# Conditioned transformer step with linear attention, DFT mixing and gated feed-forward

A Trainium2 kernel in Tile, and a series of changes to it. Each change is traced through the code, then its result is given.

The kernel keeps 384 tokens as 16 feature blocks of 128 partitions and runs five phases: modulation with normalisation, gated linear attention, a DFT branch, the output projection, and the feed-forward. An fp32 weight tile of a projection arrives by DMA in `raw`, and `split` turns it into a high half (`ACT.copy`) and a low half (a subtraction), so `gemm` makes three matmul passes per block. Generators such as `ada_rest` are stepped between projections to fill gaps. PSUM is divided into `psm` with three slots and `pss` with five, a bank each, and a tile waits for a slot until an earlier tile of its tag has had its last access. The compute engines' queues follow the order of the code, and data dependences between engines are tracked by Tile.

## The inputs

The reference program's inputs, by name, type and shape:

~~~text
x_prompt: float32 [1, 128, 2048]
x_sample: float32 [1, 256, 2048]
state_gla_fwd: float32 [1, 1, 4, 128, 256]
state_gla_bwd: float32 [1, 1, 4, 128, 256]
c: float32 [1, 2048]
c_ctx: float32 [2048]
w_ada: float32 [1, 2048, 12288]
b_ada: float32 [1, 12288]
norm_pre_mix: float32 [1, 2048]
norm_post_mix: float32 [1, 2048]
norm_pre_ffn: float32 [1, 2048]
norm_post_ffn: float32 [1, 2048]
w_in: float32 [1, 2048, 4128]
w_a2_fwd: float32 [1, 16, 512]
b_a_fwd: float32 [1, 512]
w_a2_bwd: float32 [1, 16, 512]
b_a_bwd: float32 [1, 512]
gla_out_norm: float32 [1, 4, 256]
w_br_gla: float32 [1, 1024, 2048]
w_br_four: float32 [1, 1024, 2048]
w_gate: float32 [1, 2048, 4096]
b_gate: float32 [1, 4096]
w_out: float32 [1, 2048, 2048]
w_ffn_gate: float32 [1, 2048, 5632]
w_ffn_up: float32 [1, 2048, 5632]
w_ffn_down: float32 [1, 5632, 2048]
~~~

## The kernel

This version passes the check below. Parts that the changes do not touch are left out, as marked.

~~~python
import math
from contextlib import ExitStack
import numpy as np
import concourse.bass as bass
import concourse.tile as tile
from concourse import mybir
from concourse._compat import with_exitstack
from concourse.masks import make_identity
F32 = mybir.dt.float32
F32R = mybir.dt.float32r
U32 = mybir.dt.uint32
AF = mybir.ActivationFunctionType
ALU = mybir.AluOpType
PSUM = bass.MemoryType.PSUM
DRAM = bass.MemoryType.DRAM
ENG = mybir.EngineType
P = 128
D = 2048
KT = D // P
TC = 128
TL = 256
T = TC + TL
CH = 64
NH = 4
DK = 128
DV = 256
TAU = 16.0
EPS = 1e-6
FF = 5632
FT = FF // P
FC = 4
NFC = FT // FC
G = 1024
XU = 2
GD = 256
C_TRI = 0
C_MASK = 512
C_SELS = 640
C_SELR = C_SELS + 2
C_SEL32 = C_SELR + 64
C_CR = C_SEL32 + 32
C_CT = C_CR + 129 + 128 + 129
C_LT = C_CT + 2 * TC
NC = C_LT + 2 * 2 * TL
def _constants():
# ... lines 46 to 68 left out
    for base, n in ((C_CT, TC), (C_LT, TL)):
# ... lines 70 to 74 left out
        for k, m in enumerate((np.cos(ang) * sc, np.sin(ang) * sc)):
            c[:, base + k * w : base + (k + 1) * w] = m.reshape(kk, P, n).transpose(1, 0, 2).reshape(P, w)
    return c
@with_exitstack
def tile_step(ctx: ExitStack, tc: tile.TileContext, a, o):
    nc = tc.nc
    PE, ACT, DVE, POOL, SP = nc.tensor, nc.scalar, nc.vector, nc.gpsimd, nc.sync
    ctx.enter_context(nc.allow_non_contiguous_dma(reason="small column loads"))
    const = ctx.enter_context(tc.tile_pool(name="const", bufs=1))
    actp = ctx.enter_context(tc.tile_pool(name="actp", bufs=1))
    wp = ctx.enter_context(tc.tile_pool(name="wp", bufs=4))
    dram = ctx.enter_context(tc.tile_pool(name="dram", bufs=1, space=DRAM))
    cond = const.tile([P, KT, 2], F32, name="cond")
    SP.dma_start(cond, a["cond"])
    spad = const.tile([P, KT, 32], F32, name="spad")
    POOL.memset(spad, 0.0)
    eps_t = const.tile([P, 1], F32, name="eps_t")
    ones = const.tile([P, P], F32, name="ones")
    POOL.memset(eps_t, EPS)
    POOL.memset(ones, 1.0)
    ident = const.tile([P, P], F32, name="ident")
    make_identity(nc, ident)
    cols = const.tile([P, 6, KT], F32, name="cols_b")
    norms = const.tile([P, 4, KT], F32, name="norms")
    bgate = const.tile([P, 32], F32, name="bgate")
    gnorm = const.tile([P, 8], F32, name="gnorm")
    mods = const.tile([P, 6, KT, 2], F32, name="mods")
    bsc1 = const.tile([P, 2, KT], F32, name="bsc1")
    msx = const.tile([P, 3], F32, name="msx")
    sel32 = const.tile([P, 32], F32, name="sel32")
    selr = const.tile([P, 64], F32, name="selr")
    tmp1 = const.tile([P, 1], F32, name="tmp1")
    ctx.enter_context(tc.manual_schedule(engines={ENG.PE, ENG.Activation, ENG.DVE, ENG.Pool}))
    segs = ((0, TC, 0), (TC, T, 1))
    def alloc_A():
        return tuple(actp.tile([P, KT, T], F32R, tag=f"A_{n}", name=f"A_{n}") for n in ("hi", "lo"))
    def alloc_r(t, name):
        return tuple(actp.tile([P, 8, T], F32R, tag=f"{t}_{n}", name=f"{name}_{n}") for n in ("hi", "lo"))
    def halves(t):
        tl = [actp.tile([P, 8, T], F32, tag=f"{t}_{n}", name=f"{t}{n}") for n in ("hi", "lo")]
        return lambda k: tl[k // 8][:, k % 8, :], tl
    def two(w, i):
        return [w[i, 0], w[i, 1]]
    srcs = [a["w_v"][k] for k in range(KT)]
    for i in range(XU, 8):
# ... lines 120 to 124 left out
    LEAD = 7
# ... lines 126 to 133 left out
    HEAD = 3
# ... lines 135 to 141 left out
    def ffn_srcs(kind, c, j):
        if kind == "d":
            return [a["w_d"][c, j]]
        return two(a["w_" + kind], c * FC + j)
    first = [ffn_srcs(*u) for u in ffn_order[:HEAD]]
    srcs += [f[g] for g in range(2) for f in first]
# ... lines 148 to 151 left out
    def load(raw=None):
        src = next(srcs, None)
        if src is not None:
            if raw is None:
                raw = wp.tile([P, G], F32, tag="raw", name="raw", bufs=2)
            SP.dma_start(raw, src)
            raws.append(raw)
    def split(at=None, eng=DVE):
        if raws:
            raw = raws.pop(0)
            hi, lo = (
                p.tile([P, G], F32R, tag=t, name=n, bufs=b)
                for n, (p, t, b) in zip(("whi", "wlo"), at or ((wp, "whi", 4), (wp, "wlo", 4)))
            )
            ACT.copy(hi, raw)
            eng.tensor_sub(lo, raw, hi.bitcast(F32))
            ready.append((hi, lo))
    def push(at=None, eng=DVE):
        load()
        split(at, eng)
    def take():
        return ready.pop(0)
    def grab():
        w = take()
        push()
        return w
    def step(side):
        if side is not None:
            next(side, None)
    def gemm(dst, w, x, kts, n=P, n0=0, k0=0, first=True, last=True):
        for k in range(kts):
            for j, (wi, xi) in enumerate(((0, 0), (0, 1), (1, 0))):
                PE.matmul(
                    dst, w[wi][:, k * n + n0 : k * n + n0 + P], x[xi][:, k0 + k, :],
                    start=first and k == 0 and j == 0, stop=last and k == kts - 1 and j == 2,
                )
    def proj(pool, x, dst, side=None):
        p = pool.tile([P, T], F32, tag="mm", name="pmm")
        for g in range(2):
            gemm(p, grab(), x, 8, k0=8 * g, first=g == 0, last=g == 1)
            if g:
                dst(p)
            step(side)
    def paced(gen, rate):
        due = 0.0
        while True:
            due += rate[0]
            while due >= 1.0:
                due -= 1.0
                if next(gen, 1) is not None:
                    return
            yield
    def split_act(hi, lo, src):
        ACT.copy(hi, src)
        DVE.tensor_sub(lo, src, hi.bitcast(F32))
    def tok_sum(dst, *src):
        for t in range(3):
            for n, s in enumerate(src):
                PE.matmul(
                    dst[:, t : t + 1], s[:, t * P : (t + 1) * P], ones[:, 0:1],
                    start=n == 0, stop=n == len(src) - 1,
                )
    def warm(dst, n):
        for _ in range(n):
            PE.matmul(dst, ones, spad.rearrange("p a b -> p (a b)")[:, 0:T], start=True, stop=True)
    def rsqrt(dst, src, scale):
        ACT.activation(dst, src, AF.Sqrt, bias=eps_t[:, 0:1], scale=scale)
        DVE.reciprocal(dst, dst)
    def rows(pool, dst, r, bufs=2):
        dg = pool.tile([P, T], F32, tag="sq", name="diag", bufs=bufs)
        for t in range(3):
            DVE.tensor_scalar_mul(dg[:, t * P : (t + 1) * P], ident, r[:, t : t + 1])
        PE.matmul(dst, ones, dg, start=True, stop=True)
    hT = alloc_A()
    vrow = actp.tile([P, 3, 1024], F32, tag="B_hi", name="vrow")
    psm = ctx.enter_context(tc.tile_pool(name="psm", bufs=3, space=PSUM))
    pss = ctx.enter_context(tc.tile_pool(name="pss", bufs=5, space=PSUM))
    with ExitStack() as s:
        pa = s.enter_context(tc.tile_pool(name="pa", bufs=1))
        pb = s.enter_context(tc.tile_pool(name="pb", bufs=2))
        slabs = {}
        def load_slab(kb):
            slabs[kb] = [pb.tile([P, KT // 2, 256], F32, tag="slab", name="slab", bufs=5) for _ in range(2)]
            for n, sl in enumerate(slabs[kb]):
                SP.dma_start(sl, a["w_ada1"][kb, :, n * (KT // 2) : (n + 1) * (KT // 2), :])
        xraw = {}
        def load_w(kb):
            load()
            xraw[kb] = pb.tile([P, XU * P], F32, tag="xraw", name="xraw", bufs=2)
            SP.dma_start(xraw[kb], a["w_x"][kb])
        def split_w(kb):
            split()
            hi, lo = (wp.tile([P, G], F32R, tag=n, name=n, bufs=4) for n in ("whi", "wlo"))
            hi, lo = hi[:, 0 : XU * P], lo[:, 0 : XU * P]
            raw = xraw.pop(kb)
            ACT.copy(hi, raw)
            DVE.tensor_sub(lo, raw, hi.bitcast(F32))
            return take(), (hi, lo)
        xn, xnt = halves("C")
        for q in range(4):
# ... lines 252 to 256 left out
        cst = pa.tile([P, 2], F32, name="cstA")
# ... lines 258 to 262 left out
        wlr = pa.tile([P, KT, 32], F32, name="wlr")
# ... lines 264 to 268 left out
        scr = actp.tile([P, 8, T], F32, tag="B_lo", name="scr")
        pv = [psm.tile([P, 512], F32, tag="mm", name="pv") for _ in range(3)]
        pv += [pss.tile([P, 512], F32, tag="side", name="pv") for _ in range(3)]
        pgm = pss.tile([P, 512], F32, tag="side", name="pgm")
        pgv, pmod = pgm[:, 0:256], pgm[:, 256:272]
        px = pss.tile([P, T], F32, tag="side", name="px")
        def gemv(kb, ks=range(KT)):
            slab = slabs[kb]
            for k in ks:
                q = 32 * (k % 4)
                PE.matmul(
                    pgv[q : q + 32, :], spad[:, k, :], slab[k // (KT // 2)][:, k % (KT // 2), :],
                    start=k < 4, stop=k >= KT - 4,
                )
        def passes(w):
            return ((0, w[0]), (0, w[1]), (1, w[0]))
        def vprod(kb, w, parts, ts=range(3)):
            js = passes(w)
# ... lines 287 to 291 left out
            for j, t, g in order:
                x_, w_ = js[j]
                PE.matmul(
                    pv[2 * t + g], hT[x_][:, kb, t * P : (t + 1) * P], w_[:, g * 512 : (g + 1) * 512],
                    start=kb == 0 and j == 0, stop=kb == KT - 1 and j == 2,
                )
        xacc = [pa.tile([P, T], F32, name=f"xacc{u}") for u in range(XU)]
        lracc = pa.tile([P, T], F32, name="lracc")
        def flush(acc, first, dst=None):
            if first:
                DVE.tensor_copy(acc, px)
            else:
                DVE.tensor_add(dst if dst is not None else acc, acc, px)
        def xprod(u, kb, w):
            def mm():
                for j, (x_, w_) in enumerate(passes(w)):
                    PE.matmul(px, w_[:, u * P : (u + 1) * P], hT[x_][:, kb, :], start=j == 0, stop=j == 2)
            return mm, lambda dst=None: flush(xacc[u], kb == 0, dst)
        def lrprod(kb):
            def mm():
                for q in range(4):
                    PE.matmul(
                        px[32 * q : 32 * q + 32, :], wlr[:, kb + q, :], scr[:, (kb + q) % 8, :], start=True, stop=True,
                    )
            return mm, lambda dst=None: flush(lracc, kb == 0, dst)
        ACT.activation(spad[:, :, 0:2], cond, AF.Silu)
        ACT.activation(tmp1, eps_t, AF.Sqrt)
        qs = [pa.tile([P, T], F32, name=f"qsA{n}") for n in range(2)]
        for k in range(KT):
            sq = qs[k] if k < 2 else scr[:, 4 + k % 4, :]
            ACT.activation(sq, xn(k), AF.Square)
            if k >= 2:
                DVE.tensor_add(qs[k % 2], qs[k % 2], sq)
        DVE.tensor_scalar_add(bsc1[:, 0, :], cols[:, 1, :], 1.0)
        DVE.tensor_scalar_add(bsc1[:, 1, :], cols[:, 4, :], 1.0)
        warm(px, 10)
        tok_sum(pmod[:, 8:11], *qs)
        gemv(0, range(KT // 2))
        DVE.tensor_scalar_mul(msx, pmod[:, 8:11], 1.0 / D)
        r0 = pa.tile([P, 3], F32, name="r0")
        rsqrt(r0, msx, 1.0)
        rows(pb, px, r0, 1)
        rstd = pa.tile([P, T], F32, name="rstdA")
        ACT.copy(rstd, px)
        prev = None
        for kb in range(KT):
            if kb and kb + 1 < KT:
                load_slab(kb + 1)
                load_w(kb + 1)
            gemv(kb, range(0 if kb else KT // 2, KT))
            todo = []
            if kb and kb % 4 == 0:
                todo.append(lrprod(kb - 4))
            if kb:
# ... lines 346 to 348 left out
            def pe_x(n):
                if todo[n]:
                    todo[n][0]()
# ... lines 352 to 356 left out
            ev = pb.tile([P, 256], F32, tag="ev", name="ev")
# ... lines 358 to 362 left out
            for m in range(2):
                PE.matmul(
                    pm[:, 2 * m : 2 * m + 2], ev[:, m * P : (m + 1) * P], cst[:, 0:2], start=True, stop=True,
                )
            pe_x(1)
            DVE.tensor_scalar(
                mods[:, 1, kb, :], pm[:, 2:4], bsc1[:, 0, kb : kb + 1], norms[:, 0, kb : kb + 1],
                op0=ALU.add, op1=ALU.mult,
            )
            DVE.tensor_scalar_add(mods[:, 0, kb, :], pm[:, 0:2], cols[:, 0, kb : kb + 1])
            for lo, hi, c in segs:
                DVE.tensor_scalar(
                    hf[:, lo:hi], hf[:, lo:hi], mods[:, 1, kb, c : c + 1], mods[:, 0, kb, c : c + 1],
                    op0=ALU.mult, op1=ALU.add,
                )
            flushes[1]()
# ... lines 379 to 389 left out
        cgt = actp.tile([P, 8, T], F32, tag="C_lo", name="cg")
# ... lines 391 to 395 left out
        lrflush(cgt[:, 6, :])
        push()
        qk = actp.tile([P, 8, T], F32, tag="B_lo", name="qk")
        for t in range(3):
            vprod(KT - 1, prev[0], range(3), (t,))
            if t < XU:
                mm, fl = xprod(t, KT - 1, prev[1])
                mm()
                fl(qk[:, t, :])
            ACT.copy(vrow[:, t, 0:512], pv[2 * t])
            DVE.tensor_copy(vrow[:, t, 512:1024], pv[2 * t + 1])
            if t:
                push()
    adap = ctx.enter_context(tc.tile_pool(name="adap", bufs=1))
    def ada_rest(todo):
        for m in todo:
            for half in range(2):
                acc = adap.tile([P, 2, 1024], F32, tag="adacc", name="adacc")
                for k in range(KT):
                    w = adap.tile([P, 1024], F32, tag="adaw", name="adaw", bufs=2)
                    SP.dma_start(w, a["w_ada"][m - 2, half, k])
                    for c in range(2):
                        if k == 0:
                            DVE.tensor_scalar_mul(acc[:, c, :], w, spad[:, k, c : c + 1])
                        else:
                            DVE.scalar_tensor_tensor(
                                acc[:, c, :], w, spad[:, k, c : c + 1], acc[:, c, :], op0=ALU.mult, op1=ALU.add,
                            )
                    yield
                yield
                pr = pss.tile([P, 256], F32, tag="side", name="pr")
                for c in range(2):
                    for j in range(4):
                        PE.matmul(
                            pr[32 * j : 32 * j + 32, :], selr[:, 32 * c : 32 * c + 32],
                            acc[:, c, j * 256 : (j + 1) * 256], start=c == 0, stop=c == 1,
                        )
                ev = adap.tile([P, 256], F32, tag="adev", name="adev")
                ACT.copy(ev, pr)
                yield
                pt = pss.tile([P, 2, P], F32, tag="side", name="ptm")
# ... lines 437 to 447 left out
    gates_d = dram.tile([32, P, T], F32, name="gates_d")
    qT, kT = qk[:, 0:4, :], qk[:, 4:8, :]
    on = actp.tile([P, 3, 1024], F32, tag="C_hi", name="on")
# ... lines 451 to 454 left out
    with ExitStack() as s:
        pg = s.enter_context(tc.tile_pool(name="pg", bufs=1))
        tri = pg.tile([P, 512], F32R, name="tri")
        mask = pg.tile([P, 2, CH], U32, name="mask")
        ss = pg.tile([P, 3, 4], F32, name="ss")
        def hf(c):
            return slice(64 * (c % 2), 64 * (c % 2) + 64)
        def chunks(x):
            return x.rearrange("p (t c i) -> p t c i", t=3, c=2)
        def gla():
            for h in range(NH):
                kr = pss.tile([P, 3, P], F32, tag="side", name="kr")
                for t in range(3):
                    PE.transpose(kr[:, t, :], kT[:, h, t * P : (t + 1) * P], ident)
                krs = pg.tile([P, 3, P], F32, tag="krs", name="krs")
                ACT.copy(krs, kr)
                att = pg.tile([P, 3, P], F32, tag="att", name="att")
                POOL.memset(att, 0.0)
                s0 = []
                for d in range(2):
                    s0.append(pg.tile([P, DV], F32, tag=f"s0{d}", name="s0"))
# ... lines 476 to 479 left out
                for d in range(2):
                    z = pss.tile([P, 3, P], F32, tag="side", name="z")
# ... lines 482 to 486 left out
                    la = pg.tile([P, 3, P], F32, tag=f"la{d}", name="la")
# ... lines 488 to 491 left out
                    lah = pg.tile([P, 3, P], F32R, tag=f"lah{d}", name="lah")
                    lal = pg.tile([P, 3, P], F32R, tag=f"lal{d}", name="lal")
# ... lines 494 to 497 left out
                for d in range(2):
                    lah, lal = lasplit[d]
                    bT = pss.tile([P, T], F32, tag="side", name="bT")
# ... lines 501 to 506 left out
                    sx = pss.tile([P, 2, P], F32, tag="side", name="sx")
# ... lines 508 to 511 left out
                    eb = pg.tile([P, T], F32, tag=f"eb{d}", name="eb")
                    ACT.activation(eb, bT, AF.Exp)
                    ki = pg.tile([P, T], F32, tag=f"ki{d}", name="ki")
                    ACT.activation(ki, bT, AF.Exp, scale=-1.0)
                    ko = pg.tile([P, 2, P], F32, tag=f"ko{d}", name="ko")
                    ACT.activation(ko, sx, AF.Exp)
                    qi = pg.tile([P, T], F32, tag=f"qi{d}", name="qi")
# ... lines 519 to 523 left out
                    kc = pg.tile([P, 3, CH], F32, tag=f"kc{d}", name="kc")
                    DVE.tensor_mul(kc, chunks(ki)[:, :, d, :], tot.to_broadcast([P, 3, CH]))
                    dc = pg.tile([P, 1], F32, tag=f"dc{d}", name="dc")
# ... lines 527 to 535 left out
                for d in range(2):
                    qi, ki = qin[d], kin[d]
                    at = pss.tile([P, 3, CH], F32, tag="side", name="at")
# ... lines 539 to 547 left out
                    else:
                        am = pg.tile([P, 3, CH], F32, tag="am", name="am")
# ... lines 550 to 555 left out
                cr = pss.tile([P, 3, CH], F32, tag="side", name="cr")
# ... lines 557 to 568 left out
                S = {}
                for d in range(2):
                    for n in range(2):
                        t = n * (1 + d)
                        dl = pss.tile([P, DV], F32, tag="side", name="dl")
                        PE.matmul(dl, kout[d][:, n, :], vrow[:, t, h * DV : (h + 1) * DV], start=True, stop=True)
                        new = pg.tile([P, DV], F32, tag=f"S{d}{n}", name="S")
# ... lines 576 to 584 left out
                for t in range(3):
                    po = pss.tile([P, DV], F32, tag="side", name="po")
# ... lines 587 to 592 left out
                    junk = pg.tile([P, DV], F32, tag="junk", name="junk")
                    ACT.activation(junk, po, AF.Square, accum_out=ss[:, t, h : h + 1])
                    yield
            rs = pg.tile([P, 3, 4], F32, name="rs")
# ... lines 597 to 603 left out
        def keep(t, i):
            return lambda p: ACT.copy(t[:, i, :], p)
        for i in range(XU, 4):
            proj(psm, hT, keep(qT, i), ada)
        plr = pss.tile([P, T], F32, tag="side", name="plr")
# ... lines 609 to 617 left out
        def side():
            while True:
                next(gl, None)
                next(ada, None)
                yield
        sd = side()
        rate[0] = 0.8
        for i in range(32):
            def gate(p, i=i):
                g = pg.tile([P, T], F32, tag="gz", name="gz", bufs=2)
                ACT.activation(g, p, AF.Identity, bias=bgate[:, i : i + 1])
                SP.dma_start(gates_d[i], g)
# ... lines 630 to 634 left out
        for i in range(8):
            def gcol(p, i=i):
                pt = pss.tile([P, T], F32, tag="side", name="pt")
                for t in range(3):
                    PE.transpose(pt[:, t * P : (t + 1) * P], on[:, t, i * P : (i + 1) * P], ident)
                g = pg.tile([P, T], F32, tag="eb0", name="gs")
                ACT.activation(g, p, AF.Silu)
                og = pg.tile([P, T], F32, tag="eb1", name="og")
                DVE.scalar_tensor_tensor(og, g, gnorm[:, i : i + 1], pt, op0=ALU.mult, op1=ALU.mult)
                split_act(oT[0][:, i, :], oT[1][:, i, :], og)
            proj(psm, hT, gcol, ada)
    fT = alloc_r("C", "f")
    with ExitStack() as s:
        pc = s.enter_context(tc.tile_pool(name="pc", bufs=1))
        b0 = C_CR
        cd = pc.tile([P, NC - b0], F32, name="cd")
        SP.dma_start(cd, a["consts"][:, b0:NC])
        fs = {}
        nyq = pc.tile([P, 3, 4, 32], F32, name="nyq")
        POOL.memset(nyq, 0.0)
        done, fo_a = [0], []
        def dft():
            xcs = {}
            def left(dst, stat, m, q0=None):
                for lat, base, n in ((0, C_CT - b0, TC), (1, C_LT - b0, TL)):
                    kk = n // P
                    for k in range(kk):
                        c0 = base + m * kk * n + k * n
                        PE.matmul(
                            dst[:, TC * lat : TC * lat + n], stat(lat + k), cd[:, c0 : c0 + n],
                            start=k == 0, stop=k == kk - 1,
                        )
            for g in range(4):
# ... lines 668 to 670 left out
                xc = pc.tile([P, 3, 2, 2, P], F32, tag="xc", name="xc")
                for t in range(3):
                    px = pss.tile([P, 257], F32, tag="side", name="px")
                    ts = slice(t * P, (t + 1) * P)
                    e, d = fs[g][:, 0, ts], fs[g][:, 1, ts]
                    PE.matmul(px[:, 129:257], d, cd[:, 129:257], start=True, stop=True)
                    PE.matmul(px[:, 0:129], e, cd[:, 0:129], start=True, stop=False)
                    PE.matmul(
                        px[:, 0:129], fs[g][0:1, 1, ts], cd[0:1, 257:386], start=False, stop=True,
                    )
                    for m, c0 in enumerate((0, 129)):
                        ACT.copy(xc[:, t, m], px[:, c0 : c0 + P].unsqueeze(1).to_broadcast([P, 2, P]))
                    ACT.copy(nyq[:, t, g, 0:1], px[:, 128:129])
                yield
                off = (P - 32 * g) % P
                pp = pss.tile([P, T], F32, tag="side", name="pp")
                pq = pss.tile([P, T], F32, tag="side", name="pq")
# ... lines 688 to 690 left out
                sq = pc.tile([P, T], F32, tag="fsin", name="fsin")
                ACT.copy(sq, pq)
                for i, op in ((0, DVE.tensor_sub), (1, DVE.tensor_add)):
                    f = pc.tile([P, T], F32, tag=f"ft{i}", name="ft")
# ... lines 695 to 697 left out
            pn = pss.tile([P, T], F32, tag="side", name="pn")
# ... lines 699 to 711 left out
        def side():
            while True:
                next(df, None)
                next(ada, None)
                yield
        sd = side()
        for i in range(8):
            def fo(p, i=i):
                if i % 2 == 0:
                    fo_a.append(pc.tile([P, T], F32, tag="fa", name="fa"))
                    ACT.copy(fo_a[-1], p)
                else:
                    f = fs[i // 2] = pc.tile([P, 2, T], F32, tag="fs", name="fs", bufs=2)
                    DVE.tensor_add(f[:, 0, :], fo_a[-1], p)
                    DVE.tensor_sub(f[:, 1, :], fo_a[-1], p)
                    done[0] = i + 1
            proj(psm, hT, fo, sd)
        gates = {}
        gorder = iter(branch_order)
        def gate_of():
            b = next(gorder, None)
            if b is not None:
                g = pc.tile([P, T], F32, tag="gate", name="gate", bufs=4)
                SP.dma_start(g, gates_d[b[1] + (16 if b[0] == "b" else 0)])
                ACT.activation(g, g, AF.Sigmoid)
                gates[b] = g
# ... lines 738 to 742 left out
        for n, (b, i) in enumerate(branch_order):
# ... lines 744 to 748 left out
            p = psm.tile([P, T], F32, tag="mm", name="pmm")
            gemm(p, grab(), oT if b == "a" else fT, 8)
            g = gates.pop((b, i))
            if b == "a":
                mA[i] = pc.tile([P, T], F32, tag="mA", name="mA", bufs=8)
                DVE.tensor_mul(mA[i], g, p)
            else:
                y = pc.tile([P, T], F32, tag="yb", name="yb", bufs=2)
                DVE.tensor_mul(y, g, p)
                POOL.tensor_add(y, y, mA[i])
                if late:
                    split_act(*late.pop())
                late.append((mT[0][:, i, :], mT[1][:, i, :], y))
            step(sd)
        split_act(*late.pop())
    mg32, _ = halves("B")
    x1, x1t = halves("C")
    with ExitStack() as s:
        pe = s.enter_context(tc.tile_pool(name="pe", bufs=2))
# ... lines 768 to 772 left out
        qs = [pe.tile([P, T], F32, tag=f"qs{n}", name="qs", bufs=1) for n in range(3)]
        def add_sq(total, src, first):
            sq = total if first else pe.tile([P, T], F32, tag="sq", name="sq")
            ACT.activation(sq, src, AF.Square)
            return None if first else sq
        def wout(p, i):
            sq0 = add_sq(qs[0], p, i == 0)
            for lo, hi, c in segs:
                ACT.mul(mg32(i)[:, lo:hi], p[:, lo:hi], mods[:, 2, i, c : c + 1])
            sq2 = add_sq(qs[2], mg32(i), i == 0)
            if i == 0:
                DVE.tensor_mul(qs[1], mg32(i), x1(i))
            else:
                DVE.tensor_add(qs[0], qs[0], sq0)
                pr = pe.tile([P, T], F32, tag="sg", name="pr")
                DVE.tensor_mul(pr, mg32(i), x1(i))
                DVE.tensor_add(qs[1], qs[1], pr)
                DVE.tensor_add(qs[2], qs[2], sq2)
        rate[0] = 0.4
        spare_h = ((pe, "hid_hi", 2), (pe, "hid_lo", 2))
        for i in range(KT):
            p = psm.tile([P, T], F32, tag="mm", name="pmm")
            for g in range(2):
                w = grab()
                if i == KT - 1 and g:
                    raw2 = adap.tile([P, 2, G], F32, tag="adacc", name="raw2")
                    load(raw2[:, 0, :])
                    load(raw2[:, 1, :])
                    split(spare_h)
                    split(((adap, "adaw", 2), (adap, "adaw", 2)), POOL)
                    load()
                gemm(p, w, mT, 8, k0=8 * g, first=g == 0, last=g == 1)
                if g:
                    wout(p, i)
                step(ada)
            if i == KT - 4:
                for _ in ada_gen:
                    pass
        pw = psm.tile([P, T], F32, tag="mm", name="pw")
        warm(pw, 2)
        pst = [pss.tile([P, 8], F32, tag="side", name=f"pst{n}") for n in range(2)]
        tok_sum(pst[0][:, 0:3], qs[0])
        for n in range(2):
            tok_sum(pst[1][:, 4 * n : 4 * n + 3], qs[n + 1])
        r = pe.tile([P, 2, 3], F32, name="r12", bufs=1)
        rsqrt(r[:, 0, :], pst[0][:, 0:3], 1.0 / D)
        rr = pe.tile([P, 2, T], F32, tag="rr", name="rr", bufs=1)
        prow = pss.tile([P, T], F32, tag="side", name="prow")
        rows(pe, prow, r[:, 0, :])
        warm(pw, 1)
        split(spare_h, POOL)
        u = pe.tile([P, 2, 3], F32, name="u12", bufs=1)
        DVE.scalar_tensor_tensor(u[:, 0, :], pst[1][:, 4:7], 0.5, r[:, 0, :], op0=ALU.mult, op1=ALU.mult)
        DVE.tensor_add(u[:, 0, :], u[:, 0, :], pst[1][:, 0:3])
        DVE.scalar_tensor_tensor(u[:, 1, :], u[:, 0, :], 2.0 / D, r[:, 0, :], op0=ALU.mult, op1=ALU.mult)
        DVE.tensor_add(u[:, 1, :], u[:, 1, :], msx)
        rsqrt(r[:, 1, :], u[:, 1, :], 1.0)
        ACT.copy(rr[:, 0, :], prow)
        prow2 = pss.tile([P, T], F32, tag="side", name="prow2")
        rows(pe, prow2, r[:, 1, :])
        warm(pw, 3)
        def res_a(k):
            t1 = pe.tile([P, T], F32, tag="t1", name="t1", bufs=3)
            if k == 0:
                DVE.tensor_mul(t1, mg32(k), prow)
            else:
                POOL.tensor_mul(t1, mg32(k), rr[:, 0, :])
            (POOL if k % 3 == 2 else DVE).tensor_add(x1(k), t1, x1(k))
        zs = {}
        def res_b(k):
            z = pe.tile([P, T], F32, tag="hf", name="z", bufs=4)
            if k % 3 == 2 or k == 0:
                r2 = prow2 if k == 0 else rr[:, 1, :]
                for lo, hi, c in segs:
                    DVE.scalar_tensor_tensor(
                        z[:, lo:hi], x1(k)[:, lo:hi], mods[:, 4, k, c : c + 1], r2[:, lo:hi],
                        op0=ALU.mult, op1=ALU.mult,
                    )
                    ACT.activation(h2[0][:, k, lo:hi], z[:, lo:hi], AF.Identity, bias=mods[:, 3, k, c : c + 1])
            else:
                DVE.tensor_mul(z, x1(k), rr[:, 1, :])
                for lo, hi, c in segs:
                    ACT.activation(
# ... lines 856 to 860 left out
        def res_c(k):
            z = zs.pop(k)
            if k % 3 == 2 or k == 0:
                for lo, hi, c in segs:
                    DVE.scalar_tensor_tensor(
                        h2[1][:, k, lo:hi], z[:, lo:hi], mods[:, 3, k, c : c + 1], h2[0][:, k, lo:hi].bitcast(F32),
                        op0=ALU.add, op1=ALU.subtract,
                    )
            else:
                DVE.tensor_sub(h2[1][:, k, :], z, h2[0][:, k, :].bitcast(F32))
        h2 = alloc_A()
        hp = [
            (pss if u == 0 else psm).tile([P, T], F32, tag="mm" if u else "side", name="pmm") for u in range(HEAD)
        ]
        LAG = 2
# ... lines 876 to 878 left out
        for k in range(KT + 1):
# ... lines 880 to 885 left out
            if k:
                if k % 8 == 1:
                    hw = [take() for _ in range(HEAD)]
                for n, (j, m) in enumerate(((0, 0), (1, 0), (0, 1))):
                    for u in range(HEAD):
                        PE.matmul(
                            hp[u], hw[u][j][:, ((k - 1) % 8) * P : ((k - 1) % 8 + 1) * P], h2[m][:, k - 1, :],
                            start=k == 1 and n == 0, stop=k == KT and n == 2,
                        )
            if k == 14:
                push(None, POOL)
        for u in range(HEAD - 1):
            push()
        hid, sgs = {}, {}
        acc, _ = None, None
        def gate_dst(p, c, j):
            sgs[j] = pe.tile([P, T], F32, tag="sg", name="sg")
            ACT.activation(sgs[j], p, AF.Silu)
        def up_dst(p, c, j):
            if j == 0:
                hid[c] = tuple(
                    pe.tile([P, FC, T], F32R, tag=f"hid_{n}", name=f"hid_{n}") for n in ("hi", "lo")
                )
            hf = pe.tile([P, T], F32, tag="hf", name="hfE", bufs=4)
            DVE.tensor_mul(hf, sgs.pop(j), p)
            split_act(hid[c][0][:, j, :], hid[c][1][:, j, :], hf)
# ... lines 912 to 915 left out
        def down(c, i, side):
            w = grab()
            for q in range(2):
                p = pss.tile([P, T], F32, tag="side", name="pdn")
# ... lines 920 to 925 left out
                else:
                    f = pe.tile([P, T], F32, tag="hf", name="ff", bufs=4)
                    DVE.tensor_add(f, acc(k), p)
                    if late:
                        DVE.tensor_add(qs[0], qs[0], late.pop())
                    if k == KT - 1:
                        sq = pe.tile([P, T], F32, tag="sq", name="sq")
                        DVE.tensor_mul(sq, f, f)
                    else:
                        sq = add_sq(qs[0], f, k == 0)
                    if k:
                        late.append(sq)
# ... lines 938 to 942 left out
        for kind, c, j in ffn_order[HEAD:]:
            if kind == "d":
                if c == 0 and j == 0:
                    acc, _ = halves("B")
                if c == NFC - 1 and j == 0:
# ... lines 948 to 950 left out
                    qs[0] = pe.tile([P, T], F32, tag="qs0", name="qsE", bufs=1)
                down(c, j, ada)
            else:
                proj(psm, h2, lambda p: dst_of[kind](p, c, j), ada)
        py = {}
        def put(k, pool, tag):
            py[k] = pool.tile([P, T], F32, tag=tag, name="py")
            PE.matmul(py[k], ident, x1(k), start=True, stop=False)
        for k in (4, 5, 8):
            put(k, psm, "mm")
        pst = pss.tile([P, 4], F32, tag="side", name="pstE")
        tok_sum(pst[:, 0:3], qs[0], late.pop())
        r3 = pe.tile([P, 3], F32, name="r3", bufs=1)
        rsqrt(r3, pst[:, 0:3], 1.0 / D)
        for k in (9, 14):
            put(k, pss, "side")
        prow = pss.tile([P, T], F32, tag="side", name="prowE")
        rows(pe, prow, r3)
        rr = pe.tile([P, T], F32, tag="rr", name="rrE", bufs=1)
        ACT.copy(rr, prow)
        put(15, pss, "side")
        ys = {}
        def scale(k, eng, tag, bufs, r):
            ys[k] = pe.tile([P, T], F32, tag=tag, name="yE", bufs=bufs)
            eng.tensor_mul(ys[k], acc(k), r)
        def finish(k, eng):
            if k in py:
                PE.matmul(py[k], ident, ys[k], start=False, stop=True)
                ACT.copy(x1(k), py[k])
            else:
                eng.tensor_add(x1(k), x1(k), ys[k])
            (ACT if k in py else SP).dma_start(o["yT"][:, k, :], x1(k))
        def step_y(n, k):
            if k in py:
                scale(k, DVE, "sq", 2, rr if n else prow)
                finish(k, DVE)
            elif k in ys:
                finish(k, DVE)
            else:
                scale(k, DVE, "hf", 4, rr)
        s.enter_context(tc.manual_schedule(engines={ENG.PE, ENG.Activation, ENG.DVE, ENG.Pool, ENG.SP}))
        pool_ks = [2, 3, 10, 11]
        for n, k in enumerate((4, 0, 5, 0, 8, 1, 9, 1, 14, 6, 15, 6, 7, 12, 7, 12, 13, 13)):
            if n % 4 == 1 and pool_ks:
                scale(pool_ks[0], POOL, "t1", 3, rr)
            step_y(n, k)
            if n % 4 == 1 and pool_ks:
                finish(pool_ks.pop(0), POOL)
def _tiles(w, n=P):
    k, m = w.shape
    kg = G // n
    return w.reshape(k // (P * kg), kg, P, m // n, n).transpose(3, 0, 2, 1, 4).reshape(m // n, -1, P, G)
def kernel(**inputs):
    import concourse.bacc as _bacc
# ... lines 1005 to 1050 left out
    for n, v in d.items():
        v = np.ascontiguousarray(v)
        arrays[f"in_{n}"] = v
        args[n] = nc.dram_tensor(f"in_{n}", v.shape, _mybir.dt.from_np(v.dtype), kind="ExternalInput").ap()
    for n, shape in (("yT", (P, KT, T)), ("s", (2, NH, DK, DV))):
        outs[n] = nc.dram_tensor(f"out_{n}", shape, F32, kind="ExternalOutput").ap()
# ... lines 1057 to 1059 left out
    y = r["out_yT"].transpose(2, 1, 0).reshape(T, D)
    return (
        np.ascontiguousarray(y[:TC])[None],
        np.ascontiguousarray(y[TC:])[None],
# ... lines 1064 to 1067 left out
~~~

## The check

Each version is built for the chip and then run in the instruction-level simulator with its race detector on. The run must end, and the outputs must be finite and agree with the reference within bounds. A version can fail by a data race (a PSUM bank conflict among them), a semaphore race, a deadlock, NaN or inf, wrong values, a read of memory that it has not written, or a refusal by the build. The simulator fills memory that was never written with NaN and refuses most reads of bytes that still belong to an earlier tile. Tile gives a tile its slot at its first write; tiles of one tag take their slots in the order in which the code first writes them, while other ready work may be reordered; a deadlock over slots is found when the kernel is built.

## Change 1, to the kernel above

~~~diff
--- before.py
+++ after.py
@@ -166,9 +166,9 @@
             ACT.copy(hi, raw)
             eng.tensor_sub(lo, raw, hi.bitcast(F32))
             ready.append((hi, lo))
-    def push(at=None, eng=DVE):
+    def push(at=None):
         load()
-        split(at, eng)
+        split(at)
     def take():
         return ready.pop(0)
     def grab():
@@ -211,9 +211,6 @@
                     dst[:, t : t + 1], s[:, t * P : (t + 1) * P], ones[:, 0:1],
                     start=n == 0, stop=n == len(src) - 1,
                 )
-    def warm(dst, n):
-        for _ in range(n):
-            PE.matmul(dst, ones, spad.rearrange("p a b -> p (a b)")[:, 0:T], start=True, stop=True)
     def rsqrt(dst, src, scale):
         ACT.activation(dst, src, AF.Sqrt, bias=eps_t[:, 0:1], scale=scale)
         DVE.reciprocal(dst, dst)
@@ -324,7 +321,8 @@
                 DVE.tensor_add(qs[k % 2], qs[k % 2], sq)
         DVE.tensor_scalar_add(bsc1[:, 0, :], cols[:, 1, :], 1.0)
         DVE.tensor_scalar_add(bsc1[:, 1, :], cols[:, 4, :], 1.0)
-        warm(px, 10)
+        for _ in range(10):
+            PE.matmul(px, ones, spad.rearrange("p a b -> p (a b)")[:, 0:T], start=True, stop=True)
         tok_sum(pmod[:, 8:11], *qs)
         gemv(0, range(KT // 2))
         DVE.tensor_scalar_mul(msx, pmod[:, 8:11], 1.0 / D)
@@ -780,6 +778,10 @@
             for lo, hi, c in segs:
                 ACT.mul(mg32(i)[:, lo:hi], p[:, lo:hi], mods[:, 2, i, c : c + 1])
             sq2 = add_sq(qs[2], mg32(i), i == 0)
+            if i == KT - 1:
+                pr = pe.tile([P, T], F32, tag="sg", name="pr")
+                DVE.tensor_mul(pr, mg32(i), x1(i))
+                return sq0, pr, sq2
             if i == 0:
                 DVE.tensor_mul(qs[1], mg32(i), x1(i))
             else:
@@ -802,35 +804,38 @@
                     split(((adap, "adaw", 2), (adap, "adaw", 2)), POOL)
                     load()
                 gemm(p, w, mT, 8, k0=8 * g, first=g == 0, last=g == 1)
+                if i == KT - 1 and g:
+                    part = pss.tile([P, 12], F32, tag="side", name="part")
+                    for n in range(3):
+                        tok_sum(part[:, 4 * n : 4 * n + 3], qs[n])
                 if g:
-                    wout(p, i)
+                    last = wout(p, i)
                 step(ada)
             if i == KT - 4:
                 for _ in ada_gen:
                     pass
-        pw = psm.tile([P, T], F32, tag="mm", name="pw")
-        warm(pw, 2)
         pst = [pss.tile([P, 8], F32, tag="side", name=f"pst{n}") for n in range(2)]
-        tok_sum(pst[0][:, 0:3], qs[0])
-        for n in range(2):
-            tok_sum(pst[1][:, 4 * n : 4 * n + 3], qs[n + 1])
+        for n in range(3):
+            tok_sum(pst[n > 0][:, 4 * (n == 2) : 4 * (n == 2) + 3], last[n])
+        sums = pe.tile([P, 12], F32, name="sums", bufs=1)
+        DVE.tensor_copy(sums, part)
         r = pe.tile([P, 2, 3], F32, name="r12", bufs=1)
-        rsqrt(r[:, 0, :], pst[0][:, 0:3], 1.0 / D)
+        DVE.tensor_add(sums[:, 0:3], sums[:, 0:3], pst[0][:, 0:3])
+        rsqrt(r[:, 0, :], sums[:, 0:3], 1.0 / D)
         rr = pe.tile([P, 2, T], F32, tag="rr", name="rr", bufs=1)
         prow = pss.tile([P, T], F32, tag="side", name="prow")
         rows(pe, prow, r[:, 0, :])
-        warm(pw, 1)
         split(spare_h, POOL)
         u = pe.tile([P, 2, 3], F32, name="u12", bufs=1)
-        DVE.scalar_tensor_tensor(u[:, 0, :], pst[1][:, 4:7], 0.5, r[:, 0, :], op0=ALU.mult, op1=ALU.mult)
-        DVE.tensor_add(u[:, 0, :], u[:, 0, :], pst[1][:, 0:3])
+        DVE.tensor_add(sums[:, 4:11], sums[:, 4:11], pst[1][:, 0:7])
+        DVE.scalar_tensor_tensor(u[:, 0, :], sums[:, 8:11], 0.5, r[:, 0, :], op0=ALU.mult, op1=ALU.mult)
+        DVE.tensor_add(u[:, 0, :], u[:, 0, :], sums[:, 4:7])
         DVE.scalar_tensor_tensor(u[:, 1, :], u[:, 0, :], 2.0 / D, r[:, 0, :], op0=ALU.mult, op1=ALU.mult)
         DVE.tensor_add(u[:, 1, :], u[:, 1, :], msx)
         rsqrt(r[:, 1, :], u[:, 1, :], 1.0)
         ACT.copy(rr[:, 0, :], prow)
         prow2 = pss.tile([P, T], F32, tag="side", name="prow2")
         rows(pe, prow2, r[:, 1, :])
-        warm(pw, 3)
         def res_a(k):
             t1 = pe.tile([P, T], F32, tag="t1", name="t1", bufs=3)
             if k == 0:
@@ -893,7 +898,7 @@
                             start=k == 1 and n == 0, stop=k == KT and n == 2,
                         )
             if k == 14:
-                push(None, POOL)
+                push()
         for u in range(HEAD - 1):
             push()
         hid, sgs = {}, {}
@@ -962,13 +967,12 @@
         tok_sum(pst[:, 0:3], qs[0], late.pop())
         r3 = pe.tile([P, 3], F32, name="r3", bufs=1)
         rsqrt(r3, pst[:, 0:3], 1.0 / D)
-        for k in (9, 14):
+        for k in (9, 14, 15):
             put(k, pss, "side")
         prow = pss.tile([P, T], F32, tag="side", name="prowE")
         rows(pe, prow, r3)
         rr = pe.tile([P, T], F32, tag="rr", name="rrE", bufs=1)
         ACT.copy(rr, prow)
-        put(15, pss, "side")
         ys = {}
         def scale(k, eng, tag, bufs, r):
             ys[k] = pe.tile([P, T], F32, tag=tag, name="yE", bufs=bufs)
~~~

The change drops the warm-up matmuls outside the first phase, sums the last output block's squares separately from `qs` through `part`, `sums` and `pst`, moves one `push` to DVE, and moves `put(15, ...)` earlier. Two things are to be checked: whether `pss` has a slot for every "side" tile at its first write, and whether every column read from `part` and `pst[1]` has been written.

From the last block on, the "side" tiles are first written in the order `part`, `pst0`, `pst1`, `prow`, `prow2`, `hp[0]`, and `pss` has `bufs=5`. The sixth can take the slot of `part`, whose last reader, `DVE.tensor_copy(sums, part)`, waits for none of the later tiles. At the end `pstE`, `py[9]`, `py[14]`, `py[15]` and `prowE` make five. The slots suffice.

`part` is `[P, 12]`. The calls `tok_sum(part[:, 4 * n : 4 * n + 3], qs[n])` write columns 0–2, 4–6 and 8–10, so columns 3, 7 and 11 stay unwritten. `DVE.tensor_copy(sums, part)` reads all twelve. Those three columns still hold bytes of an earlier "side" tile, such as `pr` of `ada_rest`, which is 256 columns wide, and the simulator refuses the read.

`pst[1][:, 0:7]` has the same gap at column 3, but its `tensor_add` updates `sums`, so the copy is met first. Only columns 0–2, 4–6 and 8–10 of `sums` enter `r` and `u`; a chip would carry stale words in unused columns without harm.

Verdict: it reads memory that it has not written, or goes out of bounds.

Result: the version read memory that it had not written, or went out of bounds.

~~~text
RuntimeError: Attempt to read data for psum tensor part_8554 (id: 221) accessed memory that's potentially conflicting with
  - pr_6201 (line 424, id: 172)
~~~

## Change 2, to the kernel above

~~~diff
--- before.py
+++ after.py
@@ -166,9 +166,9 @@
             ACT.copy(hi, raw)
             eng.tensor_sub(lo, raw, hi.bitcast(F32))
             ready.append((hi, lo))
-    def push(at=None, eng=DVE):
+    def push(at=None):
         load()
-        split(at, eng)
+        split(at)
     def take():
         return ready.pop(0)
     def grab():
@@ -830,7 +830,6 @@
         ACT.copy(rr[:, 0, :], prow)
         prow2 = pss.tile([P, T], F32, tag="side", name="prow2")
         rows(pe, prow2, r[:, 1, :])
-        warm(pw, 3)
         def res_a(k):
             t1 = pe.tile([P, T], F32, tag="t1", name="t1", bufs=3)
             if k == 0:
@@ -893,7 +892,7 @@
                             start=k == 1 and n == 0, stop=k == KT and n == 2,
                         )
             if k == 14:
-                push(None, POOL)
+                push()
         for u in range(HEAD - 1):
             push()
         hid, sgs = {}, {}
@@ -962,13 +961,12 @@
         tok_sum(pst[:, 0:3], qs[0], late.pop())
         r3 = pe.tile([P, 3], F32, name="r3", bufs=1)
         rsqrt(r3, pst[:, 0:3], 1.0 / D)
-        for k in (9, 14):
+        for k in (9, 14, 15):
             put(k, pss, "side")
         prow = pss.tile([P, T], F32, tag="side", name="prowE")
         rows(pe, prow, r3)
         rr = pe.tile([P, T], F32, tag="rr", name="rrE", bufs=1)
         ACT.copy(rr, prow)
-        put(15, pss, "side")
         ys = {}
         def scale(k, eng, tag, bufs, r):
             ys[k] = pe.tile([P, T], F32, tag=tag, name="yE", bufs=bufs)
~~~

The change removes the `eng` argument of `push`, so the split at `k == 14` uses DVE, deletes `warm(pw, 3)`, and issues `put(15, pss, "side")` before `prowE` is written. Two things are to be checked: whether the five "side" slots cover `pstE`, three `py` tiles and `prowE` in the new order, and whether the split on DVE fills its `wlo` tile before a matmul reads it.

The "side" tiles now come in the order `pstE`, `py[9]`, `py[14]`, `py[15]`, `prowE`: five tiles on five slots, with no sixth after them. Each `put` matmul reads `ident` and `x1(k)`, both complete by then, so it waits on nothing that follows. `prowE` gets the fifth slot even while the three `py` tiles are held for `finish`. Block 15 is still in `py` when the final tuple reaches it.

At `k == 14` `split` runs `ACT.copy(hi, raw)` and then `DVE.tensor_sub(lo, raw, hi.bitcast(F32))`. `wp` has four `wlo` slots. `ready` is first in, first out, and the pairs in `wp` stand ahead of the three put in `hid_*` and `adaw`. Three are taken at `k == 1` and last read at `k == 8`, so at most one slot is still in use and DVE waits on no later matmul. The new pair is taken only after this loop, and its reader depends on the subtraction.

The deleted `warm(pw, 3)` only rewrote the product that `warm(pw, 2)` had already stored.

Verdict: it passes the check.

Result: the version passed the check.

## Change 3, on top of change 2

~~~diff
--- before.py
+++ after.py
@@ -211,9 +211,6 @@
                     dst[:, t : t + 1], s[:, t * P : (t + 1) * P], ones[:, 0:1],
                     start=n == 0, stop=n == len(src) - 1,
                 )
-    def warm(dst, n):
-        for _ in range(n):
-            PE.matmul(dst, ones, spad.rearrange("p a b -> p (a b)")[:, 0:T], start=True, stop=True)
     def rsqrt(dst, src, scale):
         ACT.activation(dst, src, AF.Sqrt, bias=eps_t[:, 0:1], scale=scale)
         DVE.reciprocal(dst, dst)
@@ -324,7 +321,8 @@
                 DVE.tensor_add(qs[k % 2], qs[k % 2], sq)
         DVE.tensor_scalar_add(bsc1[:, 0, :], cols[:, 1, :], 1.0)
         DVE.tensor_scalar_add(bsc1[:, 1, :], cols[:, 4, :], 1.0)
-        warm(px, 10)
+        for _ in range(10):
+            PE.matmul(px, ones, spad.rearrange("p a b -> p (a b)")[:, 0:T], start=True, stop=True)
         tok_sum(pmod[:, 8:11], *qs)
         gemv(0, range(KT // 2))
         DVE.tensor_scalar_mul(msx, pmod[:, 8:11], 1.0 / D)
@@ -808,8 +806,6 @@
             if i == KT - 4:
                 for _ in ada_gen:
                     pass
-        pw = psm.tile([P, T], F32, tag="mm", name="pw")
-        warm(pw, 2)
         pst = [pss.tile([P, 8], F32, tag="side", name=f"pst{n}") for n in range(2)]
         tok_sum(pst[0][:, 0:3], qs[0])
         for n in range(2):
@@ -819,7 +815,6 @@
         rr = pe.tile([P, 2, T], F32, tag="rr", name="rr", bufs=1)
         prow = pss.tile([P, T], F32, tag="side", name="prow")
         rows(pe, prow, r[:, 0, :])
-        warm(pw, 1)
         split(spare_h, POOL)
         u = pe.tile([P, 2, 3], F32, name="u12", bufs=1)
         DVE.scalar_tensor_tensor(u[:, 0, :], pst[1][:, 4:7], 0.5, r[:, 0, :], op0=ALU.mult, op1=ALU.mult)
@@ -967,6 +962,7 @@
         rows(pe, prow, r3)
         rr = pe.tile([P, T], F32, tag="rr", name="rrE", bufs=1)
         ACT.copy(rr, prow)
+        put(15, pss, "side")
         ys = {}
         def scale(k, eng, tag, bufs, r):
             ys[k] = pe.tile([P, T], F32, tag=tag, name="yE", bufs=bufs)
~~~

The change deletes `warm` and tile `pw`, writes the first warm-up loop inline, and adds a `put(15, pss, "side")` after the copy into `rr`, beside the one already in the loop. Two things are to be checked: whether the second `py[15]` tile can get a "side" slot without waiting on later work, and whether `finish(15, ...)` adds to and reads a tile that holds `x1(15)` exactly once.

Before the added call, `pstE`, `py[9]`, `py[14]`, the first `py[15]` and `prowE` fill the five slots of `pss`, so the second `py[15]` is a sixth tile. `pstE` is last read by the `AF.Sqrt` activation in `rsqrt(r3, pst[:, 0:3], 1.0 / D)`. `rows(pe, prow, r3)` needs `r3`, so that read precedes the `prowE` matmul, which stands ahead of the added `put` on PE. The first `py[15]` has one accessor, its own matmul. Both slots come free without any later work.

`py[k]` is replaced by the second call, so `finish(15, ...)` uses only the second tile. Its matmul has `start=True`, which the Trainium skill's page "PSUM — Partial Sum Buffer" describes as clearing the bank's bits and overwriting the outputs, whatever the slot held. It therefore holds `x1(15)` once. `finish` adds `ys[15]` with `start=False`, and `ACT.copy` reads the sum.

The inlined loop issues the ten matmuls that `warm(px, 10)` issued. `pw` carried only products of `ones` and `spad`, so its removal gives back an "mm" slot.

Verdict: it passes the check.

Result: the version passed the check.

## Change 4, on top of change 3

~~~diff
--- before.py
+++ after.py
@@ -778,6 +778,10 @@
             for lo, hi, c in segs:
                 ACT.mul(mg32(i)[:, lo:hi], p[:, lo:hi], mods[:, 2, i, c : c + 1])
             sq2 = add_sq(qs[2], mg32(i), i == 0)
+            if i == KT - 1:
+                pr = pe.tile([P, T], F32, tag="sg", name="pr")
+                DVE.tensor_mul(pr, mg32(i), x1(i))
+                return sq0, pr, sq2
             if i == 0:
                 DVE.tensor_mul(qs[1], mg32(i), x1(i))
             else:
@@ -800,25 +804,32 @@
                     split(((adap, "adaw", 2), (adap, "adaw", 2)), POOL)
                     load()
                 gemm(p, w, mT, 8, k0=8 * g, first=g == 0, last=g == 1)
+                if i == KT - 1 and g:
+                    part = pss.tile([P, 9], F32, tag="side", name="part")
+                    for n in range(3):
+                        tok_sum(part[:, 3 * n : 3 * n + 3], qs[n])
                 if g:
-                    wout(p, i)
+                    last = wout(p, i)
                 step(ada)
             if i == KT - 4:
                 for _ in ada_gen:
                     pass
         pst = [pss.tile([P, 8], F32, tag="side", name=f"pst{n}") for n in range(2)]
-        tok_sum(pst[0][:, 0:3], qs[0])
-        for n in range(2):
-            tok_sum(pst[1][:, 4 * n : 4 * n + 3], qs[n + 1])
+        for n in range(3):
+            tok_sum(pst[n > 0][:, 3 * (n == 2) : 3 * (n == 2) + 3], last[n])
+        sums = pe.tile([P, 9], F32, name="sums", bufs=1)
+        DVE.tensor_copy(sums, part)
         r = pe.tile([P, 2, 3], F32, name="r12", bufs=1)
-        rsqrt(r[:, 0, :], pst[0][:, 0:3], 1.0 / D)
+        DVE.tensor_add(sums[:, 0:3], sums[:, 0:3], pst[0][:, 0:3])
+        rsqrt(r[:, 0, :], sums[:, 0:3], 1.0 / D)
         rr = pe.tile([P, 2, T], F32, tag="rr", name="rr", bufs=1)
         prow = pss.tile([P, T], F32, tag="side", name="prow")
         rows(pe, prow, r[:, 0, :])
         split(spare_h, POOL)
         u = pe.tile([P, 2, 3], F32, name="u12", bufs=1)
-        DVE.scalar_tensor_tensor(u[:, 0, :], pst[1][:, 4:7], 0.5, r[:, 0, :], op0=ALU.mult, op1=ALU.mult)
-        DVE.tensor_add(u[:, 0, :], u[:, 0, :], pst[1][:, 0:3])
+        DVE.tensor_add(sums[:, 3:9], sums[:, 3:9], pst[1][:, 0:6])
+        DVE.scalar_tensor_tensor(u[:, 0, :], sums[:, 6:9], 0.5, r[:, 0, :], op0=ALU.mult, op1=ALU.mult)
+        DVE.tensor_add(u[:, 0, :], u[:, 0, :], sums[:, 3:6])
         DVE.scalar_tensor_tensor(u[:, 1, :], u[:, 0, :], 2.0 / D, r[:, 0, :], op0=ALU.mult, op1=ALU.mult)
         DVE.tensor_add(u[:, 1, :], u[:, 1, :], msx)
         rsqrt(r[:, 1, :], u[:, 1, :], 1.0)
@@ -962,7 +973,6 @@
         rows(pe, prow, r3)
         rr = pe.tile([P, T], F32, tag="rr", name="rrE", bufs=1)
         ACT.copy(rr, prow)
-        put(15, pss, "side")
         ys = {}
         def scale(k, eng, tag, bufs, r):
             ys[k] = pe.tile([P, T], F32, tag=tag, name="yE", bufs=bufs)
~~~

The change sums `qs` into `part` before the last block's `wout`, adds that block's terms from `pst` in `sums`, and drops the later `put(15, pss, "side")`. Two things are to be checked: whether the columns of `part`, `pst[1]` and `sums` are all written and match in meaning where read, and whether each block's terms, the last included, are counted exactly once.

`tok_sum(part[:, 3 * n : 3 * n + 3], qs[n])` writes columns 0–2, 3–5 and 6–8 of the nine-column `part`, and the copy into `sums` reads those nine. Each column is a single matmul with `start=True`; by the Trainium skill's page "PSUM — Partial Sum Buffer" this clears bits and not data, so neighbouring columns survive. `pst[0]` gets `sq0` in 0–2; `pst[1]` gets `pr` in 0–2 and `sq2` in 3–5. The addition reads `pst[1][:, 0:6]` into `sums[:, 3:9]`, so 3–5 hold the cross products and 6–8 the squares of `mg32`. The formula for `u` reads them in those roles.

`part` is formed before `wout(p, 15)`, when `qs` holds blocks 0 to 14. At `i == KT - 1` `wout` returns before any addition into `qs`, so block 15 enters through `last` alone. `sq0` and `sq2` fill both "sq" slots, and the next users, the `diag` tiles of the two `rows` calls, wait for their `tok_sum`.

`hp[0]`, the sixth "side" tile from `part` on, finds the slot of `part` freed by the copy into `sums`. One `put(15, ...)` remains, in the loop, so `py[15]` exists and the five "side" tiles at the end fit five slots.

Verdict: it passes the check.

Result: the version passed the check.

## Change 5, to the kernel above

~~~diff
--- before.py
+++ after.py
@@ -968,7 +968,6 @@
         rows(pe, prow, r3)
         rr = pe.tile([P, T], F32, tag="rr", name="rrE", bufs=1)
         ACT.copy(rr, prow)
-        put(15, pss, "side")
         ys = {}
         def scale(k, eng, tag, bufs, r):
             ys[k] = pe.tile([P, T], F32, tag=tag, name="yE", bufs=bufs)
~~~

The change deletes the call `put(15, pss, "side")`, so block 15 no longer has a `py` tile and takes the other branches of `step_y`. Two things are to be checked: whether the final loop's order still brings block 15 through `finish` and so into `o["yT"]`, and whether the four "hf" slots cover the `ys` tiles in flight once block 15 uses that tag.

After the deletion `put` has been called for 4, 5, 8, 9 and 14, so `py` has no key 15. The final tuple `(4, 0, 5, 0, 8, 1, 9, 1, 14, 6, 15, 6, 7, 12, 7, 12, 13, 13)` names 0, 1, 6, 7, 12 and 13 twice, once to scale and once to finish. It names 15 once, at `n` equal to 10. There `k in py` is false and `k in ys` is false, so `step_y` runs only `scale(k, DVE, "hf", 4, rr)`. `pool_ks` is `[2, 3, 10, 11]` and does not bring in 15 either. `finish(15, ...)` is never called, and `finish` holds the DMA into `o["yT"][:, k, :]`.

At the "hf" tag, `ys[15]` is written and never read, so it holds its slot only for that write. The others overlap at most in pairs, such as 7 and 12, so four slots are enough and the loop runs to its end.

`o["yT"][:, 15, :]` therefore keeps its unwritten NaN. Features 1920 to 2047 of every token, in both slices of `y`, are not finite, and a chip would leave them unwritten too.

Verdict: it produces NaN or inf.

Result: the version produced NaN or inf.

~~~text
output 0 (1, 128, 2048): relative error nan (under 2e-2 is asked for); farthest at (0, 0, 1920): nan for -0.652477502822876; 16384 of 262144 elements are not finite
output 1 (1, 256, 2048): relative error nan (under 2e-2 is asked for); farthest at (0, 0, 1920): nan for 0.03766622394323349; 32768 of 524288 elements are not finite
output 2 (1, 1, 4, 128, 256): relative error 3.033e-06 (under 2e-2 is asked for); farthest at (0, 0, 3, 66, 54): 70.77325439453125 for 70.77350616455078
output 3 (1, 1, 4, 128, 256): relative error 3.462e-06 (under 2e-2 is asked for); farthest at (0, 0, 0, 49, 60): -74.21060943603516 for -74.21082305908203
~~~

## Change 6, on top of change 3

~~~diff
--- before.py
+++ after.py
@@ -778,6 +778,10 @@
             for lo, hi, c in segs:
                 ACT.mul(mg32(i)[:, lo:hi], p[:, lo:hi], mods[:, 2, i, c : c + 1])
             sq2 = add_sq(qs[2], mg32(i), i == 0)
+            if i == KT - 1:
+                pr = pe.tile([P, T], F32, tag="sg", name="pr")
+                DVE.tensor_mul(pr, mg32(i), x1(i))
+                return sq0, pr, sq2
             if i == 0:
                 DVE.tensor_mul(qs[1], mg32(i), x1(i))
             else:
@@ -800,18 +804,24 @@
                     split(((adap, "adaw", 2), (adap, "adaw", 2)), POOL)
                     load()
                 gemm(p, w, mT, 8, k0=8 * g, first=g == 0, last=g == 1)
+                if i == KT - 1 and g:
+                    part = pss.tile([P, 9], F32, tag="side", name="part")
+                    for n in range(3):
+                        tok_sum(part[:, 3 * n : 3 * n + 3], qs[n])
                 if g:
-                    wout(p, i)
+                    last = wout(p, i)
                 step(ada)
             if i == KT - 4:
                 for _ in ada_gen:
                     pass
         pst = [pss.tile([P, 8], F32, tag="side", name=f"pst{n}") for n in range(2)]
-        tok_sum(pst[0][:, 0:3], qs[0])
-        for n in range(2):
-            tok_sum(pst[1][:, 4 * n : 4 * n + 3], qs[n + 1])
+        for n in range(3):
+            tok_sum(pst[n > 0][:, 3 * (n == 2) : 3 * (n == 2) + 3], last[n])
+        sums = pe.tile([P, 9], F32, name="sums", bufs=1)
+        DVE.tensor_copy(sums, part)
         r = pe.tile([P, 2, 3], F32, name="r12", bufs=1)
-        rsqrt(r[:, 0, :], pst[0][:, 0:3], 1.0 / D)
+        DVE.tensor_add(sums[:, 0:3], sums[:, 0:3], pst[0][:, 0:3])
+        rsqrt(r[:, 0, :], sums[:, 0:3], 1.0 / D)
         rr = pe.tile([P, 2, T], F32, tag="rr", name="rr", bufs=1)
         prow = pss.tile([P, T], F32, tag="side", name="prow")
         rows(pe, prow, r[:, 0, :])
@@ -962,7 +972,6 @@
         rows(pe, prow, r3)
         rr = pe.tile([P, T], F32, tag="rr", name="rrE", bufs=1)
         ACT.copy(rr, prow)
-        put(15, pss, "side")
         ys = {}
         def scale(k, eng, tag, bufs, r):
             ys[k] = pe.tile([P, T], F32, tag=tag, name="yE", bufs=bufs)
~~~

The change sums `qs` into `part` before the last block's `wout`, sums that block's terms into `pst`, combines the two for `r[:, 0, :]`, and drops the later `put(15, pss, "side")`. Two things are to be checked: whether the tiles `sq0`, `pr` and `sq2` keep their slots until `tok_sum` reads them, and whether the columns that form `u[:, 0, :]` are written and hold totals over all blocks.

`sq0` and `sq2` take the two "sq" slots of `pe`, and `pr` takes one of its two "sg" slots. The next "sq" tile is `diag` in `rows`, whose first write waits until `tok_sum` has read `sq0`. The next "sg" tile belongs to `gate_dst`, in the feed-forward. The three tiles keep their slots until they are read.

The loop `tok_sum(pst[n > 0][:, 3 * (n == 2) : 3 * (n == 2) + 3], last[n])` puts `pr` in columns 0–2 of `pst[1]` and `sq2` in columns 3–5. The line that starts `u[:, 0, :]` still reads `pst[1][:, 4:7]`. Columns 4 and 5 are written, but column 6 is not. Its bytes still belong to an earlier "side" tile, such as `ptm` of `ada_rest`, and the simulator refuses the read.

A second fault lies behind it: `pst[1]` holds block 15 alone, shifted by one token tile at columns 4 and 5, while the sums for blocks 0 to 14 in `sums[:, 3:9]` go unused. That would show only when outputs are compared, so the read is met first. A chip would compute a wrong `u`.

Verdict: it reads memory that it has not written, or goes out of bounds.

Result: the version read memory that it had not written, or went out of bounds.

~~~text
RuntimeError: Attempt to read data for psum tensor pst1_8573 (id: 223) accessed memory that's potentially conflicting with
  - ptm_6320 (line 434, id: 176)
~~~
